# Resizing of the PSUM accumulator pool used by the projection, norm-sum and feed-forward matmuls

A Trainium2 kernel in Tile, reviewed for correctness before it was run.

## The reference

~~~python
import jax, jax.numpy as jnp
from jax import lax
import numpy as np
D_MODEL = 1024
BATCH = 1
SEQ = 256
DEPTH = 1
N_META = 16
N_HEADS = 8
HEAD_DIM = 128
ATTN_WIDTH = N_HEADS * HEAD_DIM
N_IDX_HEADS = 8
IDX_DIM = 64
TOPK_MAX = 256
CONV_WIDTH = D_MODEL
CONV_K = 3
D_FF = ((8 * D_MODEL // 3 + 255) // 256) * 256
Q_BLOCK = 128
EPS = 1e-6
IDX_SCALE = (N_IDX_HEADS ** -0.5) * (IDX_DIM ** -0.5)
_PROJ_SIZES = [ATTN_WIDTH, ATTN_WIDTH, ATTN_WIDTH,
               N_IDX_HEADS * IDX_DIM, IDX_DIM, N_IDX_HEADS,
               CONV_WIDTH, CONV_WIDTH, CONV_WIDTH,
               D_MODEL, D_MODEL]
PROJ_WIDTH = int(sum(_PROJ_SIZES))
PROJ_SPLITS = [int(s) for s in np.cumsum(_PROJ_SIZES)[:-1]]
kernel_name = "hybrid_dsa_shortconv_gated_block"
def rmsnorm(x, g):
    xf = x.astype(jnp.float32)
    y = xf * lax.rsqrt(jnp.mean(xf * xf, axis=-1, keepdims=True) + EPS)
    return (y * g.astype(jnp.float32)).astype(x.dtype)
def dsa_attention(q, k, v, q_idx, k_idx, w_idx):
    b, l = q.shape[0], q.shape[1]
    topk = min(TOPK_MAX, l // 4)
    n_blk = -(-l // Q_BLOCK)
    lp = n_blk * Q_BLOCK
    def pad(a):
        return jnp.pad(a, [(0, 0), (0, lp - l)] + [(0, 0)] * (a.ndim - 2))
    q, k, v, q_idx, k_idx, w_idx = (pad(a) for a in (q, k, v, q_idx, k_idx, w_idx))
    key_pos = jnp.arange(lp)
    def to_blocks(a):
        return jnp.moveaxis(a.reshape((b, n_blk, Q_BLOCK) + a.shape[2:]), 1, 0)
    def one_block(args):
        q_b, qi_b, w_b, start = args
        q_pos = start + jnp.arange(Q_BLOCK)
        visible = key_pos[None, :] <= q_pos[:, None]
        rel = jax.nn.relu(jnp.einsum('bthd,bsd->bths', qi_b, k_idx).astype(jnp.float32))
        score = jnp.einsum('bths,bth->bts', rel, w_b.astype(jnp.float32) * IDX_SCALE)
        score = jnp.where(visible[None], score, -jnp.inf)
        _, sel = lax.top_k(score, topk)
        k_sel = jax.vmap(lambda kb, ib: kb[ib])(k, sel)
        v_sel = jax.vmap(lambda vb, ib: vb[ib])(v, sel)
        valid = sel <= q_pos[None, :, None]
        logits = jnp.einsum('bthd,btkhd->bthk', q_b, k_sel).astype(jnp.float32) * (HEAD_DIM ** -0.5)
        logits = jnp.where(valid[:, :, None, :], logits, -jnp.inf)
        p = jax.nn.softmax(logits, axis=-1).astype(v_sel.dtype)
        return jnp.einsum('bthk,btkhd->bthd', p, v_sel)
    starts = jnp.arange(n_blk) * Q_BLOCK
    out = lax.map(one_block, (to_blocks(q), to_blocks(q_idx), to_blocks(w_idx), starts))
    out = jnp.moveaxis(out, 0, 1).reshape(b, lp, N_HEADS, HEAD_DIM)
    return out[:, :l]
def short_conv(u, w):
    return lax.conv_general_dilated(
        u, w[:, None, :].astype(u.dtype), window_strides=(1,), padding=[(CONV_K - 1, 0)],
        dimension_numbers=('NWC', 'WIO', 'NWC'), feature_group_count=u.shape[-1])
def setup_inputs(seed: int = 0) -> dict:
    key = jax.random.key(seed)
    ks = jax.random.split(key, 16)
    f32 = jnp.float32
    nrm = lambda k, shape, scale: (jax.random.normal(k, shape, f32) * scale)
    gain = lambda k: 1.0 + 0.02 * jax.random.normal(k, (DEPTH, D_MODEL), f32)
    return {
        "x": nrm(ks[0], (BATCH, SEQ, D_MODEL), 1.0),
        "meta_tokens": nrm(ks[1], (N_META, D_MODEL), 1.0),
        "norm_mix_g": gain(ks[2]),
        "w_in": nrm(ks[3], (DEPTH, D_MODEL, PROJ_WIDTH), D_MODEL ** -0.5),
        "w_attn_out": nrm(ks[4], (DEPTH, ATTN_WIDTH, D_MODEL), ATTN_WIDTH ** -0.5),
        "conv_w": nrm(ks[5], (DEPTH, CONV_K, CONV_WIDTH), CONV_K ** -0.5),
        "w_conv_out": nrm(ks[6], (DEPTH, CONV_WIDTH, D_MODEL), CONV_WIDTH ** -0.5),
        "w_out": nrm(ks[7], (DEPTH, D_MODEL, D_MODEL), D_MODEL ** -0.5),
        "norm_ffn_g": gain(ks[8]),
        "w_gate": nrm(ks[9], (DEPTH, D_MODEL, D_FF), D_MODEL ** -0.5),
        "w_up": nrm(ks[10], (DEPTH, D_MODEL, D_FF), D_MODEL ** -0.5),
        "w_down": nrm(ks[11], (DEPTH, D_FF, D_MODEL), D_FF ** -0.5),
        "norm_final_g": 1.0 + 0.02 * jax.random.normal(ks[12], (D_MODEL,), f32),
    }
def reference(x, meta_tokens, norm_mix_g, w_in, w_attn_out, conv_w, w_conv_out, w_out,
              norm_ffn_g, w_gate, w_up, w_down, norm_final_g):
    b = x.shape[0]
    meta = jnp.broadcast_to(meta_tokens[None].astype(x.dtype), (b, N_META, x.shape[-1]))
    h = jnp.concatenate([meta, x], axis=1)
    l = h.shape[1]
    for i in range(DEPTH):
        a = rmsnorm(h, norm_mix_g[i])
        proj = a @ w_in[i]
        q, k, v, qi, ki, wi, cu, cb, cc, ga, gb = jnp.split(proj, PROJ_SPLITS, axis=-1)
        y_attn = dsa_attention(q.reshape(b, l, N_HEADS, HEAD_DIM),
                               k.reshape(b, l, N_HEADS, HEAD_DIM),
                               v.reshape(b, l, N_HEADS, HEAD_DIM),
                               qi.reshape(b, l, N_IDX_HEADS, IDX_DIM), ki, wi)
        y_attn = y_attn.reshape(b, l, ATTN_WIDTH) @ w_attn_out[i]
        y_conv = (cb * short_conv(cc * cu, conv_w[i])) @ w_conv_out[i]
        mixed = jax.nn.sigmoid(ga) * y_attn + jax.nn.sigmoid(gb) * y_conv
        h = h + mixed @ w_out[i]
        f = rmsnorm(h, norm_ffn_g[i])
        h = h + (jax.nn.silu(f @ w_gate[i]) * (f @ w_up[i])) @ w_down[i]
    out = rmsnorm(h, norm_final_g)
    return out[:, N_META:]
_drawn_inputs = setup_inputs
def setup_inputs(seed=0):
    import zlib
    import numpy as np
    out = dict(_drawn_inputs(seed))
    spreads = {}
    factors = {'norm_ffn_g': 4.514, 'norm_final_g': 2.888}
    for name, (base, spread) in spreads.items():
        noise = np.random.default_rng([zlib.crc32(name.encode()), seed]).standard_normal(out[name].shape)
        drawn = base * np.exp(spread * noise) if base else spread * noise
        out[name] = __import__('jax').numpy.asarray(drawn.astype(out[name].dtype))
    for name, factor in factors.items():
        out[name] = (out[name] * factor).astype(out[name].dtype)
    return out
~~~

## The kernel before

This version passed the check below.

~~~python
from contextlib import ExitStack
import numpy as np
import concourse.bacc as bacc
import concourse.bass as bass
import concourse.tile as tile
from concourse import mybir
from concourse.bass_utils import run_bass_kernel_spmd
from concourse.masks import make_identity
F32 = mybir.dt.float32
R = mybir.dt.float32r
AF = mybir.ActivationFunctionType
OP = mybir.AluOpType
P = 128
D = 1024
KT = D // P
S = 256
META = 16
L = S + META
H = 8
HD = 128
NI = 8
DI = 64
TOPK = min(256, L // 4)
FF = 2816
NF = FF // P
EPS = 1e-6
IDX_SCALE = (NI ** -0.5) * (DI ** -0.5)
SCALE = HD ** -0.5
NEG = -3e38
BIAS = -1e30
SEEN = (P + META, L)
OFF = (0, P + META)
RAW = 7
HIS = 7
LOS = 6
AHEAD = 4
WARM = 6
START = [("w", 0, 4), ("h", 0, 2), ("h", 2, 4), ("w", 4, 8), ("h", 4, 6), ("h", 6, 8)]
EARLY_GATES = [("ga", KT - 1), ("gb", KT - 1), ("gb", KT - 2)]
def unit_order():
    units = [("qi", j) for j in range(4)] + EARLY_GATES + [("ki", 0)]
    for j in range(KT):
        units += [("cc", j), ("cu", j), ("cb", j)]
    for h in range(H):
        units += [("k", h), ("q", h), ("v", h)]
    units += [("ga", 0), ("gb", 0), ("co", 0), ("ga", 1), ("gb", 1), ("co", 1), ("ao", 0), ("ao", 1)]
    for j in range(2, KT):
        units += [u for u in (("ga", j), ("gb", j)) if u not in EARLY_GATES] + [("co", j), ("ao", j)]
    units += [("wo", j) for j in range(KT)]
    for j in range(NF):
        units += [("gate", j), ("up", j)]
    units += [("down", j) for j in range(NF)]
    return units
UNITS = unit_order()
LEAD = 4 + len(EARLY_GATES)
def program(nc, tc, h_in, params, weights, out):
    ctx = ExitStack()
    pool = lambda name, bufs: ctx.enter_context(tc.tile_pool(name=name, bufs=bufs))
    one = pool("one", 1)
    two = pool("two", 2)
    three = pool("three", 3)
    ring = pool("ring", 12)
    raws = pool("raws", RAW)
    his = pool("his", HIS)
    los = pool("los", LOS)
    acc = ctx.enter_context(tc.tile_pool(name="acc", bufs=4, space=bass.MemoryType.PSUM))
    misc = ctx.enter_context(tc.tile_pool(name="misc", bufs=4, space=bass.MemoryType.PSUM))
    ctx.enter_context(tc.manual_schedule())
    act = nc.scalar.activation
    mm = nc.tensor.matmul
    V = nc.vector
    G = nc.gpsimd
    def bank():
        return acc.tile([P, 512], F32, name="acc")
    def side():
        return misc.tile([P, 512], F32, name="misc")
    def temp(n=L):
        t = ring.tile([P, L], F32, name="temp")
        return t[:, 0:n]
    class Pair:
        def __init__(self, where, shape, name):
            self.hi = where.tile(shape, R, name=name + "_hi")
            self.lo = where.tile(shape, R, name=name + "_lo")
    class Twin:
        def __init__(self, where, n, name):
            self.both = where.tile([P, KT, 2, n], R, name=name)
            self.hi, self.lo = self.both[:, :, 0], self.both[:, :, 1]
    raw = {}
    high = {}
    got = {}
    state = {"dma": 0, "hi": 0, "lo": 0}
    pending = []
    def flush():
        while pending:
            pending.pop(0)()
    def split(hi, lo, src, now=False):
        act(hi, src, AF.Copy)
        low = lambda: V.tensor_sub(lo, src, hi.bitcast(F32))
        if now:
            low()
        else:
            pending.append(low)
    def load_to(n):
        while state["dma"] < min(n, len(UNITS)):
            i = state["dma"]
            raw[i] = raws.tile([P, D], F32, name="raw")
            nc.sync.dma_start(raw[i], weights[i])
            state["dma"] += 1
    def high_to(n):
        while state["hi"] < min(n, len(UNITS)):
            i = state["hi"]
            high[i] = his.tile([P, D], R, name="whi")
            act(high[i], raw[i], AF.Copy)
            state["hi"] += 1
    def split_to(n):
        high_to(n)
        while state["lo"] < min(n, len(UNITS)):
            i = state["lo"]
            lo = los.tile([P, D], R, name="wlo")
            V.tensor_sub(lo, raw.pop(i), high[i].bitcast(F32))
            got[i] = (high.pop(i), lo)
            state["lo"] += 1
            load_to(i + 1 + RAW)
    def ahead(i):
        split_to(i + 1 + AHEAD)
        high_to(i + 2 + AHEAD)
        flush()
    wide = temp(S)
    G.memset(wide, 1.0)
    ones = one.tile([P, 1], F32, name="ones")
    V.memset(ones, 1.0)
    act(temp(1), ones, AF.Copy)
    half = one.tile([P, 3], F32, name="half")
    V.memset(half, -0.5)
    h_all = one.tile([P, KT, L], F32, name="h_all")
    hT = h_all[:, :, META:L]
    par = one.tile([P, 6 * KT], F32, name="par")
    nc.scalar.dma_start(par, params)
    raw[0] = raws.tile([P, D], F32, name="raw")
    for what, a, b in START:
        if what == "w":
            nc.sync.dma_start(raw[0][:, a * P:b * P], weights[0, :, a * P:b * P])
        else:
            nc.sync.dma_start(h_all[:, a:b], h_in[:, a:b])
    state["dma"] = 1
    load_to(RAW)
    ident = one.tile([P, P], F32, name="ident")
    make_identity(nc, ident)
    g_mix, g_ffn, g_fin = (par[:, i * KT:i * KT + KT] for i in range(3))
    cw = par[:, 3 * KT:6 * KT]
    def warm(n):
        o = bank()
        for _ in range(n):
            mm(o[:, 0:S], wide[:, 0:P], wide, start=True, stop=True)
    ALL = [(0, META), (META, P), (META + P, P)]
    B = [(0, P), (P, P)]
    def token_sums(parts, groups, where=bank):
        o = [where() for _ in groups]
        for i, sq in enumerate(parts):
            for t, (c0, n) in enumerate(groups):
                mm(o[t][0:n, 0:1], sq[:, c0:c0 + n], ones, start=i == 0, stop=i == len(parts) - 1)
        return o
    def inverse_rms(o, groups):
        r = ring.tile([P, 3], F32, name="rt")
        if len(groups) == 3:
            V.memset(r[:, 0:1], 1.0)
        for t, (c0, n) in enumerate(groups):
            V.tensor_scalar(r[0:n, t:t + 1], o[t][0:n, 0:1], 1.0 / D, EPS, op0=OP.mult, op1=OP.add)
        r = r[:, 0:len(groups)]
        G.tensor_tensor(r, r, half[:, 0:len(groups)], OP.pow)
        return r
    def spread(r, groups):
        o = side()
        for i, (c0, n) in enumerate(groups):
            nc.tensor.transpose(o[:, c0:c0 + n], r[0:n, i:i + 1].to_broadcast([n, P]), ident[0:n, 0:n])
        return o
    aT = Twin(one, L, "aT")
    rstd = one.tile([P, L], F32, name="rstd")
    def three_passes(o, wh, wl, xh, xl, first, last):
        mm(o, wh, xh, start=first, stop=False)
        mm(o, wh, xl, start=False, stop=False)
        mm(o, wl, xh, start=False, stop=last)
    def narrow(i, src, c0=0, late=False):
        n = src.hi.shape[2]
        o = bank()[:, 0:n - c0]
        hi, lo = got.pop(i)
        w = lambda k: slice(k * P, k * P + P)
        for k in range(KT):
            xh, xl = src.hi[:, k, c0:n], src.lo[:, k, c0:n]
            if late:
                mm(o, hi[:, w(k)], xh, start=k == 0, stop=False)
                mm(o, hi[:, w(k)], xl, start=False, stop=False)
            else:
                three_passes(o, hi[:, w(k)], lo[:, w(k)], xh, xl, k == 0, k == KT - 1)
        if late:
            for k in range(KT):
                mm(o, lo[:, w(k)], src.hi[:, k, c0:n], start=False, stop=k == KT - 1)
        return o
    def halves(o):
        return o.rearrange("p (h c) -> p h c", h=2)
    def accumulate(h, o):
        V.tensor_tensor(h, h, o[:, 0:S], OP.add)
        if o.shape[1] > S:
            V.tensor_tensor(h, h, o[:, S:2 * S], OP.add)
    def total(o):
        t = temp(S)
        act(t, o[:, S:2 * S], AF.Copy)
        V.tensor_tensor(t, o[:, 0:S], t, OP.add)
        return t
    def wide_high(o, w, src, k, c0, **kw):
        mm(halves(o), w, src.both[:, k, :, c0:c0 + S], **kw)
    def wide_low(o, w, src, k, c0, **kw):
        mm(o[:, 0:S], w, src.hi[:, k, c0:c0 + S], **kw)
    def product(i, src, c0=0):
        o = bank()
        hi, lo = got.pop(i)
        w = lambda k: slice(k * P, k * P + P)
        for k in range(KT - 1):
            wide_high(o, hi[:, w(k)], src, k, c0, start=k == 0, stop=False)
            wide_low(o, lo[:, w(k)], src, k, c0, start=False, stop=False)
        k = KT - 1
        wide_low(o, lo[:, w(k)], src, k, c0, start=False, stop=False)
        wide_high(o, hi[:, w(k)], src, k, c0, start=False, stop=True)
        return o
    bias = one.tile([P, OFF[1] + L], F32, name="bias")
    qi = one.tile([P, NI, S], R, name="big2")
    scratch = one.tile([P, 2, OFF[1] + L], F32, name="scratch")
    sc, work = scratch[:, 0], scratch[:, 1]
    wsc = one.tile([P, 2, NI], F32, name="wsc")
    ki = Pair(one, [P, L], "ki")
    def indexer_keys(o):
        act(ki.hi[0:DI], o[0:DI], AF.Copy)
        act(ki.hi[DI:P], o[0:DI], AF.Copy)
        V.tensor_sub(ki.lo[0:DI], o[0:DI], ki.hi[0:DI].bitcast(F32))
        V.tensor_sub(ki.lo[DI:P], o[0:DI], ki.hi[0:DI].bitcast(F32))
        wT = temp(S)
        rows = slice(DI, DI + NI)
        V.scalar_tensor_tensor(wT[rows], o[rows, META:L], IDX_SCALE, rstd[rows, META:L], op0=OP.mult, op1=OP.mult)
        return wT[rows]
    def indexer_weights(wT):
        rows = slice(DI, DI + NI)
        o = side()
        for t in range(2):
            nc.tensor.transpose(o[:, t * NI:t * NI + NI], wT[:, t * P:t * P + P], ident[rows, rows])
        V.tensor_copy(wsc.rearrange("p t n -> p (t n)"), o[:, 0:2 * NI])
    def indexer_queries(o, j):
        rows = [(slice(e * DI, e * DI + DI), slice(DI - e * DI, P - e * DI)) for e in range(2)]
        for e, (mine, other) in enumerate(rows):
            act(qi[mine, 2 * j + e], o[mine], AF.Copy)
        for e, (mine, other) in enumerate(rows):
            V.tensor_sub(qi[other, 2 * j + e], o[mine], qi[mine, 2 * j + e].bitcast(F32))
    def scores(t, head):
        n = SEEN[t]
        o = side()
        c = slice(t * P, t * P + P)
        rows = slice((head % 2) * DI, (head % 2) * DI + DI)
        mm(o[:, 0:n], qi[:, head, c], ki.hi[:, 0:n], start=True, stop=False)
        mm(o[:, 0:n], qi[rows, head, c], ki.lo[rows, 0:n], start=False, stop=True)
        r = temp(n)
        act(r, o[:, 0:n], AF.Relu)
        s = sc[:, OFF[t]:OFF[t] + n]
        w = wsc[:, t, head:head + 1]
        if head == 0:
            V.tensor_scalar(s, r, w, None, op0=OP.mult)
        else:
            V.scalar_tensor_tensor(s, r, w, s, op0=OP.mult, op1=OP.add)
    def causal(t):
        s = sc[:, OFF[t] + SEEN[t] - P:OFF[t] + SEEN[t]]
        G.affine_select(s, s, [[-1, P]], OP.is_ge, NEG, base=0, channel_multiplier=1)
    def topk_steps(t):
        cols = slice(OFF[t], OFF[t] + SEEN[t])
        s, w, b = sc[:, cols], work[:, cols], bias[:, cols]
        rounds = -(-TOPK // 8)
        cur = s
        for i in range(rounds):
            m8 = ring.tile([P, 8], F32, name="m8")
            V.max(m8, cur)
            left = TOPK - i * 8
            if left < 8:
                V.memset(m8[:, left:8], NEG)
            V.match_replace(w, m8, cur, NEG)
            cur = w
            yield
        V.tensor_tensor(b, w, s, OP.is_equal)
        V.tensor_scalar(b, b, BIAS, None, op0=OP.mult)
        yield
    yT = Twin(one, S, "big0")
    keep = {}
    def later(tag):
        if tag not in keep:
            keep[tag] = Twin(one, S, tag)
        return keep[tag]
    attn = lambda: later("big1")
    mix = lambda: later("big2")
    steps = []
    tasks = [(t, head) for t in range(2) for head in range(NI)]
    def conv_in(j, cu):
        u = temp(S + 2)
        V.tensor_tensor(u, cu, keep.pop("cc"), OP.mult)
        taps = [temp(S) for _ in range(3)]
        for i, t in enumerate(taps):
            act(t, u[:, i:S + i], AF.Copy, scale=cw[:, j * 3 + i:j * 3 + i + 1])
        c = taps[0]
        G.tensor_tensor(c, c, taps[1], OP.add)
        G.tensor_tensor(c, c, taps[2], OP.add)
        keep["conv"] = c
    def conv_out(j, cb):
        c = keep.pop("conv")
        V.tensor_tensor(c, c, total(cb), OP.mult)
        split(yT.hi[:, j], yT.lo[:, j], c)
    def logits():
        k, q = keep["k"], keep["q"]
        o = side()
        for t in range(2):
            c = slice(t * P, t * P + P)
            three_passes(o[:, OFF[t]:OFF[t] + SEEN[t]], q.hi[:, c], q.lo[:, c], k.hi[:, 0:SEEN[t]], k.lo[:, 0:SEEN[t]],
                         True, True)
        p = three.tile([P, OFF[1] + L], F32, name="p")
        mx = ring.tile([P, 2], F32, name="mx")
        sm = ring.tile([P, 2], F32, name="sm")
        for t in range(2):
            cols = slice(OFF[t], OFF[t] + SEEN[t])
            V.tensor_tensor_reduce(p[:, cols], o[:, cols], bias[:, cols], 1.0, NEG, OP.add, OP.max, mx[:, t:t + 1])
        V.tensor_scalar(mx, mx, -SCALE, None, op0=OP.mult)
        for t in range(2):
            cols = slice(OFF[t], OFF[t] + SEEN[t])
            act(p[:, cols], p[:, cols], AF.Exp, bias=mx[:, t:t + 1], scale=SCALE, accum_out=sm[:, t:t + 1])
        keep["p"], keep["sm"] = p, sm
    def normalise():
        p, sm = keep["p"], keep["sm"]
        V.reciprocal(sm, sm)
        for t in range(2):
            cols = slice(OFF[t], OFF[t] + SEEN[t])
            V.tensor_scalar(p[:, cols], p[:, cols], sm[:, t:t + 1], None, op0=OP.mult)
    def values(h):
        vT = keep.pop("vT")
        o = side()
        nc.tensor.transpose(o[:, 0:P], vT[:, META:META + P], ident)
        nc.tensor.transpose(o[:, P:2 * P], vT[:, META + P:L], ident)
        nc.tensor.transpose(o[0:META, 2 * P:3 * P], vT[:, 0:META], ident)
        v = Pair(two, [P, 2 * P], "v")
        vm = stacks[h % 2][0]
        split(v.hi, v.lo, o[:, 0:2 * P])
        om = o[0:META, 2 * P:3 * P]
        act(vm[0:META], om, AF.Copy)
        act(vm[32:32 + META], om, AF.Copy)
        pending.append(lambda: V.tensor_sub(vm[64:64 + META], om, vm[0:META].bitcast(F32)))
        keep["v"] = v
    def turned(h):
        p = keep.pop("p")
        o = side()
        for i, c in enumerate((META, OFF[1] + META, OFF[1] + META + P)):
            nc.tensor.transpose(o[:, i * P:i * P + P], p[:, c:c + P], ident)
        om = side()
        for t in range(2):
            nc.tensor.transpose(om[0:META, t * P:t * P + P], p[:, OFF[t]:OFF[t] + META], ident)
        pt = two.tile([P, 2, 3 * P], R, name="pt")
        pm = stacks[h % 2][1]
        split(pt[:, 0], pt[:, 1], o[:, 0:3 * P])
        om = om[0:META, 0:S]
        act(pm[0:META], om, AF.Copy)
        act(pm[64:64 + META], om, AF.Copy)
        pending.append(lambda: V.tensor_sub(pm[32:32 + META], om, pm[0:META].bitcast(F32)))
        keep["pt"] = pt
    def attend(h):
        v, pt = keep.pop("v"), keep.pop("pt")
        vm, pm = stacks[h % 2]
        o = side()
        mm(halves(o), v.hi[:, 0:P], pt[:, :, 0:S], start=True, stop=False)
        mm(o[:, 0:S], v.lo[:, 0:P], pt[:, 0, 0:S], start=False, stop=False)
        mm(o[:, 0:S], vm, pm, start=False, stop=False)
        mm(o[:, P:S], v.lo[:, P:S], pt[:, 0, S:S + P], start=False, stop=False)
        mm(halves(o)[:, :, P:S], v.hi[:, P:S], pt[:, :, S:S + P], start=False, stop=True)
        split(attn().hi[:, h], attn().lo[:, h], total(o))
    def step(i):
        kind, j = UNITS[i]
        final = i == first["wo"] - 1
        if (kind, j) == ("gb", 1):
            flush()
        if not final:
            ahead(i)
        if kind == "ki":
            keep["wi"] = indexer_keys(narrow(i, aT))
        elif kind == "cc":
            o = narrow(i, aT, META - 2)
            if j:
                some_scores()
            t = temp(S + 2)
            act(t, o, AF.Copy)
            keep["cc"] = t
        elif kind == "cu":
            o = narrow(i, aT, META - 2)
            if j == 0:
                indexer_weights(keep.pop("wi"))
            some_scores()
            conv_in(j, o)
        elif kind == "cb":
            o = product(i, aT, META)
            some_scores()
            conv_out(j, o)
        elif kind == "k":
            o = narrow(i, aT)
            behind(j, 0)
            k = Pair(two, [P, L], "k")
            split(k.hi, k.lo, o)
            keep["k"] = k
        elif kind == "q":
            if j:
                normalise()
            o = total(product(i, aT, META)) if j else narrow(i, aT, META)
            q = Pair(two, [P, S], "q")
            split(q.hi, q.lo, o, now=j == 0)
            keep["q"] = q
        elif kind == "v":
            o = narrow(i, aT)
            behind(j, 2)
            vT = temp(L)
            act(vT, o, AF.Copy)
            keep["vT"] = vT
        elif kind in ("ga", "gb"):
            if (kind, j) == ("gb", 0):
                normalise()
            o = product(i, aT, META)
            if (kind, j) == ("ga", 0):
                behind(H, 0)
            if (kind, j) == ("ga", 1):
                behind(H, 2)
            if (kind, j) == ("gb", 1):
                behind(H + 1, 0)
            t = total(o)
            act(t, t, AF.Sigmoid)
            keep[kind, j] = t
        elif kind == "co":
            o = product(i, yT)
            for u in EARLY_GATES:
                if u[1] == j:
                    act(keep[u], keep[u], AF.Sigmoid)
            t = keep["gb", j]
            V.tensor_tensor(t, t, total(o), OP.mult)
        elif kind == "ao":
            o = total(product(i, attn())) if j < KT - 1 else narrow(i, attn())
            t = keep.pop(("ga", j))
            V.tensor_tensor(t, t, o, OP.mult)
            V.tensor_tensor(t, t, keep.pop(("gb", j)), OP.add)
            split(mix().hi[:, j], mix().lo[:, j], t, now=final)
        if final:
            ahead(i)
        if kind == "cb" and j in (3, 4):
            for t in stacks[j - 3]:
                clear(t)
        if steps:
            next(steps.pop(0))
    def behind(j, stage):
        if stage == 0 and j > 1:
            attend(j - 2)
        if stage == 0 and 0 < j <= H:
            logits()
            values(j - 1)
        if stage == 2 and j > 0:
            turned(j - 1)
    def some_scores():
        for _ in range(2):
            if tasks:
                t, head = tasks.pop(0)
                scores(t, head)
                if head == NI - 1:
                    causal(t)
                    steps.extend([topk_steps(t)] * (-(-TOPK // 8) + 1))
    first = {}
    for i, (kind, j) in enumerate(UNITS):
        first.setdefault(kind, i)
    warm(WARM)
    uT = Twin(one, S, "big1")
    high[0], low0 = his.tile([P, D], R, name="whi"), los.tile([P, D], R, name="wlo")
    for what, a, b in START:
        if what == "w":
            w = slice(a * P, b * P)
            V.tensor_copy(high[0][:, w], raw[0][:, w])
            G.tensor_tensor(low0[:, w], raw[0][:, w], high[0][:, w].bitcast(F32), OP.subtract)
            continue
        for k in range(a, b):
            act(uT.hi[:, k], hT[:, k], AF.Copy, scale=g_mix[:, k:k + 1])
            V.scalar_tensor_tensor(uT.lo[:, k], hT[:, k], g_mix[:, k:k + 1], uT.hi[:, k].bitcast(F32),
                                   op0=OP.mult, op1=OP.subtract)
    got[0] = (high.pop(0), low0)
    raw.pop(0)
    state["hi"] = state["lo"] = 1
    load_to(1 + RAW)
    def squares_of(ks):
        for k in ks:
            sq = temp(L)
            act(sq, h_all[:, k], AF.Square)
            if k < 2:
                sums.append(sq)
            else:
                (V, G)[k % 2].tensor_tensor(sums[k % 2], sums[k % 2], sq, OP.add)
    def normalised(ks):
        for k in ks:
            t = temp(L)
            G.tensor_tensor(t, h_all[:, k], rstd, OP.mult)
            act(aT.hi[:, k], t, AF.Copy, scale=g_mix[:, k:k + 1])
            V.scalar_tensor_tensor(aT.lo[:, k], t, g_mix[:, k:k + 1], aT.hi[:, k].bitcast(F32),
                                   op0=OP.mult, op1=OP.subtract)
    def early_gate(o, i):
        t = one.tile([P, S], F32, name=f"gate{i}")
        V.tensor_tensor(t, o, rstd[:, META:L], OP.mult)
        keep[UNITS[i]] = t
    sums = []
    o = narrow(0, uT, late=True)
    squares_of((0, 1))
    split_to(2)
    squares_of((2, 3))
    last, o = o, narrow(1, uT, late=True)
    split_to(3)
    indexer_queries(last, 0)
    squares_of((4, 5, 6, 7))
    split_to(4)
    last, o = o, narrow(2, uT)
    split_to(5)
    indexer_queries(last, 1)
    r = inverse_rms(token_sums(sums, ALL, side), ALL)
    last, o = o, narrow(3, uT)
    split_to(6)
    indexer_queries(last, 2)
    act(rstd, spread(r, ALL)[:, 0:L], AF.Copy)
    for i in range(4, LEAD):
        last, o = o, narrow(i, uT)
        split_to(i + 3)
        if i == 4:
            indexer_queries(last, 3)
        else:
            early_gate(last, i - 1)
        n = LEAD - 4
        normalised(range((i - 4) * KT // n, (i - 3) * KT // n))
    early_gate(o, LEAD - 1)
    stacks = [(one.tile([64 + META, P], R, name=f"vm{b}"), one.tile([64 + META, S], R, name=f"pm{b}")) for b in range(2)]
    def clear(t):
        zeros = temp(S)
        V.memset(zeros, 0.0)
        act(t, zeros[0:64 + META, 0:t.shape[1]], AF.Copy)
    for i in range(LEAD, first["wo"]):
        step(i)
    fT = Twin(one, S, "aT")
    sq_sum = one.tile([P, S], F32, name="sq_sum")
    def squares(j, h):
        if j == 0:
            act(sq_sum, h, AF.Square)
        else:
            sq = temp(S)
            act(sq, h, AF.Square)
            if j == KT - 1:
                return sq
            G.tensor_tensor(sq_sum, sq_sum, sq, OP.add)
    def final_rms():
        return inverse_rms(token_sums([sq_sum, sq_last], B), B)
    for j in range(KT):
        i = first["wo"] + j
        ahead(i)
        o = product(i, mix()) if j < KT - 1 else narrow(i, mix())
        h = hT[:, j]
        accumulate(h, o)
        act(fT.hi[:, j], h, AF.Copy, scale=g_ffn[:, j:j + 1])
        pending.append(lambda j=j, h=h: V.scalar_tensor_tensor(
            fT.lo[:, j], h, g_ffn[:, j:j + 1], fT.hi[:, j].bitcast(F32), op0=OP.mult, op1=OP.subtract))
        if j == KT - 1:
            flush()
        sq_last = squares(j, h)
    gu = [Twin(one, S, f"big{b}") for b in range(3)]
    rstd = rstd[:, 0:S]
    for j in range(NF):
        i = first["gate"] + 2 * j
        ahead(i)
        og = product(i, fT)
        if j == 0:
            r = final_rms()
            ahead(i + 1)
            ou = product(i + 1, fT)
            act(rstd, spread(r, B)[:, 0:S], AF.Copy)
        s = total(og)
        V.tensor_tensor(s, s, rstd, OP.mult)
        act(s, s, AF.Silu)
        G.tensor_tensor(s, s, rstd, OP.mult)
        if j:
            ahead(i + 1)
            ou = product(i + 1, fT)
        V.tensor_tensor(s, s, total(ou), OP.mult)
        split(gu[j // KT].hi[:, j % KT], gu[j // KT].lo[:, j % KT], s)
    for j in range(KT):
        o = bank()
        for k in range(NF):
            b = j * NF + k
            i = first["down"] + b // KT
            if b % KT == 0:
                ahead(i)
            hi, lo = got[i]
            w = slice((b % KT) * P, (b % KT) * P + P)
            x = gu[k // KT]
            if j == KT - 1:
                three_passes(o[:, 0:S], hi[:, w], lo[:, w], x.hi[:, k % KT], x.lo[:, k % KT], k == 0, k == NF - 1)
            elif k < NF - 1:
                wide_high(o, hi[:, w], x, k % KT, 0, start=k == 0, stop=False)
                wide_low(o, lo[:, w], x, k % KT, 0, start=False, stop=False)
            else:
                wide_low(o, lo[:, w], x, k % KT, 0, start=False, stop=False)
                wide_high(o, hi[:, w], x, k % KT, 0, start=False, stop=True)
            if b % KT == KT - 1:
                got.pop(i)
        h = hT[:, j]
        accumulate(h, o if j < KT - 1 else o[:, 0:S])
        sq_last = squares(j, h)
        act(h, h, AF.Copy, scale=g_fin[:, j:j + 1])
    tps = [[side() for _ in range(2)] for _ in range(2)]
    def turn_out(k):
        for t in range(2):
            c = (k % 4) * P
            nc.tensor.transpose(tps[t][k // 4][:, c:c + P], hT[:, k, t * P:t * P + P], ident)
    for k in range(4):
        turn_out(k)
    r = final_rms()
    for k in range(4, KT):
        turn_out(k)
    y_out = one.tile([P, 2, D], F32, name="big0")
    y = [y_out[:, t] for t in range(2)]
    for n in range(2):
        c = slice(n * 512, n * 512 + 512)
        act(y[0][:, c], tps[0][n], AF.Copy, scale=r[:, 0:1])
        V.tensor_scalar(y[1][:, c], tps[1][n], r[:, 1:2], None, op0=OP.mult)
        for t in range(2):
            nc.sync.dma_start(out[t * P:t * P + P, c], y[t][:, c])
    ctx.close()
def by_columns(w):
    n = w.shape[1]
    return w.reshape(-1, P, n // P, P).transpose(2, 0, 1, 3).reshape(-1, KT, P, P).transpose(0, 2, 1, 3).reshape(-1, P, D)
def columns(v):
    return v.reshape(-1, KT, P).transpose(2, 0, 1).reshape(P, -1)
def kernel(x, meta_tokens, norm_mix_g, w_in, w_attn_out, conv_w, w_conv_out, w_out,
           norm_ffn_g, w_gate, w_up, w_down, norm_final_g):
    f = lambda a: np.asarray(a)
    w_in = f(w_in)[0]
    sizes = [("q", 1024), ("k", 1024), ("v", 1024), ("qi", 512), ("ki", 64), ("wi", 8),
             ("cu", 1024), ("cb", 1024), ("cc", 1024), ("ga", 1024), ("gb", 1024)]
    parts, c = {}, 0
    for name, n in sizes:
        parts[name] = w_in[:, c:c + n]
        c += n
    blocks = {n: by_columns(parts[n]) for n in ("q", "k", "v", "qi", "cu", "cb", "cc", "ga", "gb")}
    blocks["ki"] = by_columns(np.concatenate([parts["ki"], parts["wi"], parts["ki"][:, 0:P - DI - NI]], axis=1))
    blocks["ao"] = by_columns(f(w_attn_out)[0])
    blocks["co"] = by_columns(f(w_conv_out)[0])
    blocks["wo"] = by_columns(f(w_out)[0])
    blocks["gate"] = by_columns(f(w_gate)[0])
    blocks["up"] = by_columns(f(w_up)[0])
    blocks["down"] = by_columns(f(w_down)[0])
    h = np.concatenate([f(meta_tokens), f(x)[0]])
    taps = f(conv_w)[0].reshape(3, KT, P).transpose(2, 1, 0).reshape(P, 3 * KT)
    arrays = {
        "h_in": h.reshape(L, KT, P).transpose(2, 1, 0),
        "params": np.concatenate([columns(f(norm_mix_g)[0]), columns(f(norm_ffn_g)[0]), columns(f(norm_final_g)), taps],
                                 axis=1),
        "weights": np.stack([blocks[kind][j] for kind, j in UNITS]),
    }
    nc = bacc.Bacc("TRN2", target_bir_lowering=False, num_devices=1)
    feeds, args = {}, {}
    for name, a in arrays.items():
        a = np.ascontiguousarray(a)
        feeds[f"in_{name}_dram"] = a
        args[name] = nc.dram_tensor(f"in_{name}_dram", a.shape, mybir.dt.from_np(a.dtype), kind="ExternalInput").ap()
    out = nc.dram_tensor("out_0_dram", (S, D), F32, kind="ExternalOutput").ap()
    with tile.TileContext(nc) as tc:
        program(nc, tc, out=out, **args)
    r = run_bass_kernel_spmd(nc, [feeds], core_ids=[0])
    return r.results[0]["out_0_dram"].reshape(1, S, D)
~~~

## The change

The kernel keeps matmul outputs in two PSUM pools: `acc` for the projection and feed-forward products, and `misc` for scores, transposes and attention. The change makes `acc` a double buffer, so that one product can accumulate while the previous one is evacuated. The two pools then take six of the eight banks instead of all eight. Arithmetic, layouts and program order are unchanged.

~~~diff
--- before.py
+++ after.py
@@ -62,9 +62,9 @@
     ring = pool("ring", 12)
     raws = pool("raws", RAW)
     his = pool("his", HIS)
     los = pool("los", LOS)
-    acc = ctx.enter_context(tc.tile_pool(name="acc", bufs=4, space=bass.MemoryType.PSUM))
+    acc = ctx.enter_context(tc.tile_pool(name="acc", bufs=2, space=bass.MemoryType.PSUM))
     misc = ctx.enter_context(tc.tile_pool(name="misc", bufs=4, space=bass.MemoryType.PSUM))
     ctx.enter_context(tc.manual_schedule())
     act = nc.scalar.activation
     mm = nc.tensor.matmul
~~~

## The check

The check is the build for the chip, then a run in the instruction-level simulator with its race detector on. The run must end, and the outputs must be finite and agree with the reference within bounds. The ways it can end:

A. it passes
B. a data race: two accesses to the same memory (SBUF, PSUM or DRAM) that nothing orders, a PSUM bank conflict among them
C. a semaphore race: a wait that different increments can meet, or an increment or clear that is not ordered with a wait and can change what the wait sees
D. deadlock or hang: instructions wait on each other for ever, whether the build finds the cycle, the simulator stops, or the run times out
E. NaN or inf turns up in an output or on the way
F. wrong values: finite, but they differ from the reference by more than the check allows
G. a read of memory that was never written or still holds another tile's data, or an access out of bounds
H. the build refuses the kernel: no space, an operand or instruction that the hardware rules do not allow, or a check of the builder such as low-precision accumulation
I. the chip stops the program with an error

## The review, before the run

Only the number of slots for the tag `acc` changes, from 4 to 2. Each tile is `[P, 512]` F32, which is 2 KiB per partition, or one bank. The Trainium skill's page "PSUM — Partial Sum Buffer" gives eight banks per partition. Space is therefore no issue (2 + 4 = 6), and no operand or value changes. What needs checking is how many `acc` tiles are live when a new one is first written.

**Warm-up and lead.** The `warm` tile has no reader and frees after its last matmul. `last, o = o, narrow(1, uT, late=True)` makes A0 and A1 live. `indexer_queries(last, 0)` reads A0 before `narrow(2, uT)` starts. The same pattern runs through the `LEAD` loop with `indexer_queries(last, 3)` and `early_gate(last, i - 1)`. The peak is exactly 2. The sums here use `token_sums(sums, ALL, side)`, so they take `misc` slots. Safe.

**`step`.** Each kind makes one product and reads it before the next step's product. The deferred case is `split(k.hi, k.lo, o)`: its subtraction of the bank sits in `pending`. The next step's `ahead(i)` calls `flush()` before any matmul of `q`, so that bank frees in time. For `q`, head 0 splits with `now=j == 0`, and later heads split a `total` temp. `behind` and `some_scores` use only `side()`. The peak is 1.

**`wo`, gate/up for j ≥ 1, `down`.** `accumulate` or `total` reads each bank before the next is opened. The peak is 1.

**End of kernel.** The four `tps` tiles fill `misc`. `final_rms()` takes two `acc` slots after the last `accumulate`. The peak is 2, so it fits.

**Gate/up at j == 0.** This place deserves the least trust. The order is:
1. `og = product(i, fT)` takes slot 1. Its only readers are in `s = total(og)`, further down.
2. `r = final_rms()` calls `token_sums([sq_sum, sq_last], B)` with the default `where=bank`, which makes two more tiles, T0 and T1.
3. In `token_sums` the part loop is outside and the group loop inside. PE therefore issues T0 start, T1 start, T0 stop, T1 stop. T0 takes slot 2 and cannot free before T1's first write, because its own second matmul comes after that write.
4. T1's first write needs a third slot. Slot 1 waits on `total(og)` and slot 2 waits on PE work behind T1.

With four slots this fits: og, T0, T1, then `ou`. Three would also do, since T0 and T1 are read into `r` before `ou` starts. Two do not.

Running the readers of `og` ahead on their own engines does not help while each engine keeps program order under `tc.manual_schedule()`. On ScalarE, `act(rstd, spread(r, B)[:, 0:S], AF.Copy)` precedes the copy in `total(og)`. That activation needs the PE transposes in `spread`, which need `r` from the GpSimd power. The power needs the VectorE `tensor_scalar` reads of T0 and T1.

The cycle is T1's first matmul → release of og → ScalarE copy of og → `act(rstd, …)` → `spread` → `r` → T1. On PE, `product(i + 1, fT)` and the transposes also stand behind T1.

A scheduler free to hoist `total(og)` above the `rstd` activation might escape. That copy depends on neither `r` nor `rstd`, and a `temp` slot could be had. The manual schedule makes such a hoist unlikely. The slot deadlock should be found while the kernel is built, before any simulation.

**Other failure kinds.** Slot reuse is ordered by releases, so fewer slots create no new race or stale read. Each PSUM tile still has a whole bank, and the accumulation groups in one tile still run one after another, so no `start=True` clears the written-bits of a group that is still open. Numerics and initialisation match the passing version.

Chances: A 4%, B 1%, C 0.5%, D 92%, E 0.3%, F 0.4%, G 0.5%, H 1%, I 0.3%.

Forecast: D.

## The result

The version deadlocked.

~~~text
DeadlockException: Deadlock detected!
Tile acc_3839 (needed by I-3841, InstMatmult from kernel.py::161) is waiting for a slot of tag 'acc' (without tag= or offset=, a tile's tag is its name) of pool 'acc' (bufs=2); all of that tag's slots are held by acc_3821, acc_3838.
Tile raw_3850 (needed by I-3851, InstDMACopy from kernel.py::107) is waiting for a slot of tag 'raw' (without tag= or offset=, a tile's tag is its name) of pool 'raws' (bufs=7); all of that tag's slots are held by raw_3627, raw_3657, raw_3687, raw_3717, raw_3747, raw_3777, raw_3817.
If the tiles on a line above must be live at the same time, raise bufs= for their tag or give some of them another tag.
  line 669, in kernel: with tile.TileContext(nc) as tc:
~~~

## The repair

A later version passed the same check. Against the failing version:

~~~diff
--- before.py
+++ after.py
@@ -63,7 +63,7 @@
     raws = pool("raws", RAW)
     his = pool("his", HIS)
     los = pool("los", LOS)
-    acc = ctx.enter_context(tc.tile_pool(name="acc", bufs=2, space=bass.MemoryType.PSUM))
+    acc = ctx.enter_context(tc.tile_pool(name="acc", bufs=4, space=bass.MemoryType.PSUM))
     misc = ctx.enter_context(tc.tile_pool(name="misc", bufs=4, space=bass.MemoryType.PSUM))
     ctx.enter_context(tc.manual_schedule())
     act = nc.scalar.activation
@@ -253,9 +253,8 @@
         n = SEEN[t]
         o = side()
         c = slice(t * P, t * P + P)
-        rows = slice((head % 2) * DI, (head % 2) * DI + DI)
         mm(o[:, 0:n], qi[:, head, c], ki.hi[:, 0:n], start=True, stop=False)
-        mm(o[:, 0:n], qi[rows, head, c], ki.lo[rows, 0:n], start=False, stop=True)
+        mm(o[:, 0:n], qi[:, head, c], ki.lo[:, 0:n], start=False, stop=True)
         r = temp(n)
         act(r, o[:, 0:n], AF.Relu)
         s = sc[:, OFF[t]:OFF[t] + n]
~~~

## Which parts matter

Each of these was run through the same check:

- only the part of the repair at lines 66 to 66 (from `acc = ctx.enter_context(tc.tile_pool(name="acc", bufs=2, space=bass.Me`) of the failing version: passed the check
- only the part of the repair at lines 256 to 258 (from `rows = slice((head % 2) * DI, (head % 2) * DI + DI)`) of the failing version: deadlocked, as before

## Why

**The fault.** The line `acc = ctx.enter_context(tc.tile_pool(name="acc", bufs=2, space=bass.MemoryType.PSUM))` gives two slots to a tag that needs three at one point. That point is the gate/up loop at `j == 0`.

**Code order there.**
1. `og = product(i, fT)` opens one bank. Its readers are in `s = total(og)`, further down.
2. `r = final_rms()` calls `token_sums([sq_sum, sq_last], B)` with the default `where=bank`. The line `o = [where() for _ in groups]` makes two more tiles.
3. `ahead(i + 1)`, `ou = product(i + 1, fT)` and `act(rstd, spread(r, B)[:, 0:S], AF.Copy)` follow.
4. Only then comes `s = total(og)`.

**The tool's numbers fit this trip.** Tiles and instructions appear to share one counter.
- `product` issues 7 × 2 + 2 = 16 matmuls. From tile `acc_3821` they are 3822 to 3837, and the next number is `acc_3838`. So `acc_3821` is `og`.
- `acc_3838` and `acc_3839` are the two norm-sum tiles. Group is the inner loop in `token_sums`, so 3840 writes the first tile and I-3841 writes the second.
- Two more matmuls (3842, 3843), the `rt` tile (3844), two `tensor_scalar` (3845, 3846) and the power (3847) follow. Then `ahead(i + 1)` makes a `wlo` tile (3848) and its subtraction (3849), then `raw_3850` and its load I-3851.

Counting down from the pool line (66) also puts the `token_sums` matmul at line 161 and the weight load at line 107, as the message says.

**Who waits for whom.** In code order the holders `acc_3821` and `acc_3838` come before the waiter I-3841.
- `acc_3838` cannot be freed, because its closing matmul, 3842, stands behind I-3841 on TensorE, and its reader stands behind that.
- `acc_3821` is freed by the two reads in `total(og)`. The ScalarE copy stands behind the `rstd` activation, which needs `spread(r, B)`, and so `r`, and so both sums. The VectorE add also stands behind the `tensor_scalar` reads of the sums.

Both holders therefore depend on the waiter.

**The second line of the message is a consequence.** Before `ahead(i + 1)` the seven `raw` slots hold weight units i+5 to i+11. The oldest is freed by subtraction 3849. On VectorE that stands behind the reads of the sums, so I-3851 waits for a slot that the first knot withholds. Nothing suggests that `RAW` is too small.

**The repair.** Restoring `bufs=4` removes the knot: `og` and both sum tiles can be live together, with one slot left for `ou`. Run alone, that part passed the check, so it is sufficient and it cures the fault.

The other part drops `rows` in `scores` and contracts the low-part product over all partitions. Run alone it deadlocked as before, so it has nothing to do with this fault.

**Not settled.** By the count above, `bufs=3` should also build, since both sum tiles are read before `ou` needs a slot; not run. Sending these sums to `side`, or placing `total(og)` before `final_rms()`, might also break the cycle; not run. Whether the schedule could ever have hoisted the reads of `og` is not shown directly, but the result agrees that it did not.

## On a chip

The build stopped, so no program reached a chip. Were the same waits issued, they would probably hang it: the Trainium skill's page "TensorE: Matmul & The Clock Gate" says matmuls start and complete in program order, so 3842 cannot pass I-3841 to complete the bank ahead of it. That is reasoned from the page and the code; not run.

## The review in hindsight

The review was right, and it named the exact place. The deciding step was counting live banks at `j == 0` rather than in the steady loop, where the peak is 1. It saw that the default `where=bank` adds two tiles while `og` is unread, and that "PE therefore issues T0 start, T1 start, T0 stop, T1 stop". The message's holders and waiter are those three tiles.

Two small gaps remain. The escape it considered, hoisting `total(og)` above the `rstd` activation, is argued from the ScalarE copy alone. Freeing `og` also needs the VectorE add in `total`, which stands behind the `tensor_scalar` reads of the sums, so both engines would have to reorder. It also says "Three would also do" as settled; the argument holds on paper but was not run.

It did not foresee the stalled `raw` load, which only follows from the same cycle.

## What to carry to other kernels

When a change lowers `bufs` for a tag, count the tiles of that tag live at once at every special trip, such as a first iteration that inserts a reduction, and not only in the steady loop. Include tiles that helpers open through a default argument. Where every one of several accumulators is first written before any of them gets its last write, and the engine keeps program order, none can be freed until all have a slot. In a deadlock message with several lines, check whether one shortage merely follows from another before raising both counts.
